# A change to a kernel

A Trainium2 kernel in Tile for eight cores. Each change is traced through the code before it is run; then its result is given, and at the end why.

## The inputs

From the reference program:

~~~python
D_MODEL = 1024
BATCH = 1
SEQ = 2048
DEPTH = 1
MIX_WIDTH = D_MODEL
SB_WIDTH = D_MODEL // 2
SB_HEADS = 8
SB_HEAD_DIM = SB_WIDTH // SB_HEADS
POOL_WIDTH = MIX_WIDTH - SB_WIDTH
POOL_WINDOWS = (2, 4, 8, 16)
POOL_GROUPS = len(POOL_WINDOWS)
POOL_GROUP_DIM = POOL_WIDTH // POOL_GROUPS
IN_WIDTH = 3 * SB_WIDTH + POOL_WIDTH
D_FF = -(-8 * D_MODEL // (3 * 256)) * 256
Q_BLOCK = 128
N_MOD = 6
EPS = 1e-6
kernel_name = "hybrid_stickbreak_pool_block"
_drawn_inputs = setup_float32
def setup_float32(seed: int = 0) -> dict:
    key = jax.random.key(0)
    ks = jax.random.split(key, 16)
    f32 = jnp.float32
    def nrm(k, shape, fan_in):
        return jax.random.normal(k, shape, f32) * fan_in ** -0.5
    def gain(k):
        return 1.0 + 0.05 * jax.random.normal(k, (DEPTH, D_MODEL), f32)
    return {
        "x": jax.random.normal(ks[0], (BATCH, SEQ, D_MODEL), f32),
        "c": jax.random.normal(ks[1], (BATCH, D_MODEL), f32),
        "w_cond": nrm(ks[2], (DEPTH, D_MODEL, N_MOD * D_MODEL), D_MODEL),
        "b_cond": 0.01 * jax.random.normal(ks[3], (DEPTH, N_MOD * D_MODEL), f32),
        "g_mix_pre": gain(ks[4]),
        "g_mix_post": gain(ks[5]),
        "w_in": nrm(ks[6], (DEPTH, D_MODEL, IN_WIDTH), D_MODEL),
        "w_pool": nrm(ks[7], (DEPTH, POOL_GROUPS, POOL_GROUP_DIM, POOL_GROUP_DIM), POOL_GROUP_DIM),
        "pool_scale": 1.0 + 0.1 * jax.random.normal(ks[8], (DEPTH, POOL_WIDTH), f32),
        "w_out": nrm(ks[9], (DEPTH, MIX_WIDTH, D_MODEL), MIX_WIDTH),
        "g_ffn_pre": gain(ks[10]),
        "g_ffn_post": gain(ks[11]),
        "w_gate": nrm(ks[12], (DEPTH, D_MODEL, D_FF), D_MODEL),
        "w_up": nrm(ks[13], (DEPTH, D_MODEL, D_FF), D_MODEL),
        "w_down": nrm(ks[14], (DEPTH, D_FF, D_MODEL), D_FF),
    }
def setup_float32(seed=0):
    import zlib
    import numpy as np
    out = dict(_drawn_inputs(seed))
    spreads = {}
    factors = {'b_cond': 3.724}
    for name, (base, spread) in spreads.items():
        noise = np.random.default_rng([zlib.crc32(name.encode()), seed]).standard_normal(out[name].shape)
        drawn = base * np.exp(spread * noise) if base else spread * noise
        out[name] = __import__('jax').numpy.asarray(drawn.astype(out[name].dtype))
    for name, factor in factors.items():
        out[name] = (out[name] * factor).astype(out[name].dtype)
    return out
def setup_inputs():
    return {k: jnp.asarray(v).astype(jnp.bfloat16) for k, v in setup_float32(0).items()}
~~~

## The kernel

This version passes the check below. Lines that stand in the diff are not repeated here, as marked.

~~~python
import numpy as np
import ml_dtypes
from concourse import mybir
import concourse.bass as bass
from concourse.masks import make_identity
A = mybir.AluOpType
F = mybir.ActivationFunctionType
AX = mybir.AxisListType
BF = mybir.dt.bfloat16
F32 = mybir.dt.float32
EPS = 1e-6
WINS = (2, 4, 8, 16)
NFF = 22
NKT = 8
def input_shard_spec():
    eight = ("core_a", "core_b", "hbm")
    return {"w_cond": (None, eight, None), "c": (None, eight)}
def _bands():
    main = np.zeros((8, 2, 128, 4, 128), np.float32)
    halo = np.zeros((8, 3, 128, 4, 128), np.float32)
    j = np.arange(128)
    for r in range(8):
        for c in range(2):
            t = c * 1024 + r * 128 + j
            for g, win in enumerate(WINS):
                cnt = np.minimum(t + 1, win).astype(np.float32)
                for i in range(128):
                    main[r, c, i, g] = np.where((i <= j) & (i > j - win), 1.0 / cnt, 0.0) - (i == j)
                for p in range(16):
                    row = np.where(p - 16 > j - win, 1.0 / cnt, 0.0)
                    if r > 0:
                        halo[r, c, (r - 1) * 16 + p, g] = row
                    elif c == 1:
                        halo[r, 2, 7 * 16 + p, g] = row
# ... lines 35 to 50 stand in the diff
            n = cc.remote_dma_broadcast_einops(dst, src, remote_sem=cc.sems[0], rearrange="R p S f -> S p R f")
            cc.wait_inc(cc.sems[0], n, acquire=[dst])
    with tc.sbuf_pool(name="sb", bufs=1) as sb, tc.psum_pool(name="ps", bufs=1) as ps:
        def pd():
            return ps.tile([128, 1024], F32, name="d", bufs=1)
# ... lines 56 to 64 stand in the diff
        win_t = regA[:, 0:16384].rearrange("p (k f) -> p k f", k=8)
        wc_t = regA[:, 16384:22528]
        wup = regA[:].rearrange("p (k f) -> p k f", k=8)
        wgate_t = sb.tile([128, 22528], BF, name="wgate")
        wgate = wgate_t[:].rearrange("p (k f) -> p k f", k=8)
        wout = sb.tile([128, 8, 1024], BF, name="wout")
        wpool = sb.tile([128, 4, 128], BF, name="wpool")
        xs = sb.tile([128, 2, 1024], BF, name="xs")
        band = sb.tile([128, 5, 4, 128], BF, name="band")
        ident = sb.tile([128, 128], BF, name="ident")
        onesb = sb.tile([128, 128], BF, name="onesb")
        onesf = sb.tile([128, 1], F32, name="onesf")
        nhalf = sb.tile([128, 1], F32, name="nhalf")
        maskb = sb.tile([128, 128], BF, name="maskb")
# ... lines 79 to 141 stand in the diff
                    nc.scalar.activation(hT[:, k], tp[:, k * 128:(k + 1) * 128], F.Identity, bias=sh[:, k:k + 1], scale=a[:, k:k + 1])
# ... lines 143 to 252 stand in the diff
                nc.tensor.matmul(pp[:, gs], lhsT=us[:, c, gs], rhs=band[:, c, g], start=True, stop=False, skip_group_check=True)
                if c == 0:
                    nc.tensor.matmul(pp[:, gs], lhsT=hal[:, 0, gs], rhs=band[:, 2, g], start=False, stop=True, skip_group_check=True)
                else:
                    nc.tensor.matmul(pp[:, gs], lhsT=hal[:, 1, gs], rhs=band[:, 3, g], start=False, stop=False, skip_group_check=True)
# ... lines 258 to 263 stand in the diff
                nc.tensor.matmul(py[:, gs], lhsT=wpool[:, g], rhs=pl[:, gs], start=True, stop=True, skip_group_check=True)
# ... lines 265 to 292 stand in the diff
                for k in range(8):
                    for q in range(4):
                        W = wgate if q < 2 else wup
# ... lines 296 to 329 stand in the diff
~~~

## The check

Each version is built for the chip and then run in the instruction-level simulator with its race detector on. The run must end, and the outputs must be finite and agree with the reference within bounds. A version can fail by a data race, a semaphore race, a deadlock, NaN or inf, wrong values, a read of memory that it has not written, or a refusal by the build. The simulator fills memory that was never written with NaN and refuses most reads of bytes that still belong to an earlier tile. Tile gives a tile its slot at its first write; tiles of one tag take their slots in the order in which the code first writes them, while other ready work may be reordered; a deadlock over slots is found when the kernel is built. The race detector takes semaphore waits and drains, with what follows from them, as order. Queue order serves between TensorE's matmuls and transposes, except in the row-tile case below; on another engine it does not order a compute instruction's write after an earlier compute instruction's read, whatever the distance. It also counts as data races, when nothing orders them, two engines on one PSUM bank and 32-partition quadrant, reads included; two matmuls from different row tiles of one tiling mode into one bank and quadrant; and two Pool instructions in which different Q7 cores both read or both write the same 16 partitions, the cores being counted from each operand's start partition. A wait on an engine's compute instruction covers its earlier compute instructions. Most reads of SBUF or PSUM bytes last written under another tensor's name are refused, padding included.

## Change 1, to the kernel above

~~~diff
--- before.py
+++ after.py
@@ -35,16 +35,20 @@
     t = np.concatenate([main, halo], axis=1).transpose(0, 2, 1, 3, 4).reshape(1024, 5 * 512)
     return np.ascontiguousarray(t.astype(ml_dtypes.bfloat16))
 def kernel(tc, ins, outs):
+    with tc.manual_schedule(engines={mybir.EngineType.PE, mybir.EngineType.Activation, mybir.EngineType.DVE, mybir.EngineType.Pool, mybir.EngineType.SP}):
+        _body(tc, ins, outs)
+def _body(tc, ins, outs):
     nc = tc.nc
     G = [list(range(8))]
     out = outs[0]
     x = ins["x"]
     w_in = ins["w_in"]
-    pid = nc.sync.partition_id()
     bands_d = nc.inline_tensor(_bands(), name="bands")
-    def ag(dst, src, pat):
+    def ag(dst, src, pat, between=None):
         with tc.collective(replica_groups=G, shared_outs=[dst], sems=1) as cc:
             n = cc.remote_dma_broadcast_einops(dst, src, remote_sem=cc.sems[0], repeat=pat)
+            if between is not None:
+                between()
             cc.wait_inc(cc.sems[0], n, acquire=[dst])
     def a2a(dst, src):
         with tc.collective(replica_groups=G, shared_outs=[dst], sems=1) as cc:
@@ -56,9 +60,9 @@
         def pg():
             return ps.tile([128, 512], F32, name="g", bufs=2)
         def pz():
-            return ps.tile([128, 512], F32, name="z", tag="z", bufs=3)
+            return ps.tile([128, 512], F32, name="z", bufs=2)
         def pt():
-            return ps.tile([128, 1024], BF, name="t", tag="z", bufs=3)
+            return ps.tile([128, 1024], BF, name="t", bufs=1)
         def pa():
             return ps.tile([128, 512], F32, name="av", bufs=1)
         regA = sb.tile([128, 22528], BF, name="regA")
@@ -79,63 +83,53 @@
         ccol = sb.tile([128, 1], BF, name="ccol")
         vrow = sb.tile([128, 128], BF, name="vrow")
         vcol = sb.tile([128, 128], F32, name="vcol")
-        nc.scalar.dma_start(out=ccol[:], in_=ins["c"][0, :].rearrange("(p o) -> p o", o=1))
-        nc.gpsimd.memset(vrow[:], 0.0)
+        rcv = [sb.tile([128, 8, 192], BF, name=f"rcv{c}") for c in range(2)]
+        kk = sb.tile([128, 2048], BF, name="kk")
+        us = sb.tile([128, 2, 512], BF, name="us")
+        hal = sb.tile([128, 2, 512], BF, name="hal")
+        scr = sb.tile([128, 1024], F32, name="scr")
+        mods = sb.tile([128, 48], F32, name="mods")
+        acol = sb.tile([128, 2, 8], F32, name="acol")
+        sc = sb.tile([128, 1], BF, name="sc")
+        sg0 = sb.tile([128, 1], F32, name="sg0")
+        nc.vector.memset(nhalf[:], -0.5)
+        nc.scalar.activation(sg0[:], nhalf[:], F.Sigmoid)
+        nc.vector.memset(onesb[:], 1.0)
+        nc.vector.memset(onesf[:], 1.0)
+        nc.vector.memset(vrow[:], 0.0)
+        make_identity(nc, ident[:])
+        nc.sync.dma_start(out=ccol[:], in_=ins["c"][0, :].rearrange("(p o) -> p o", o=1))
+        nc.sync.dma_start(out=wc_t[:, 0:1024], in_=ins["w_cond"][0, :, 0:1024])
+        nc.sync.dma_start(out=wc_t[:, 1024:2048], in_=ins["w_cond"][0, :, 1024:2048])
+        pid = nc.sync.partition_id()
+        nc.sync.dma_start(out=xs[:, 0], in_=x[0, bass.ds(pid * 128, 128), :])
         nc.scalar.dma_start(out=vrow[0:48, :], in_=ins["b_cond"][0, :].rearrange("(r f) -> r f", f=128))
         for i, n in enumerate(("g_mix_pre", "g_mix_post", "g_ffn_pre", "g_ffn_post")):
             nc.scalar.dma_start(out=vrow[48 + 8 * i:56 + 8 * i, :], in_=ins[n][0, :].rearrange("(r f) -> r f", f=128))
         nc.scalar.dma_start(out=vrow[80:84, :], in_=ins["pool_scale"][0, :].rearrange("(r f) -> r f", f=128))
-        nc.sync.dma_start(out=wc_t[:, 0:2048], in_=ins["w_cond"][0, :, 0:2048])
-        for c in range(2):
-            nc.sync.dma_start(out=xs[:, c], in_=x[0, bass.ds(pid * 128 + c * 1024, 128), :])
-        for k in range(8):
-            stg = sb.tile([128, 1024], BF, name="stg", bufs=2)
-            nc.sync.dma_start(out=stg[:], in_=w_in[0, k * 128:(k + 1) * 128, 0:1024])
-            nc.sync.dma_start(out=win_t[:, k, 1024:1536], in_=w_in[0, k * 128:(k + 1) * 128, 1024:1536])
-            nc.vector.tensor_copy(win_t[:, k, 0:1024].rearrange("p (h g f) -> p g h f", h=8, g=2), stg[:].rearrange("p (g h f) -> p g h f", g=2, h=8))
-        nc.sync.dma_start(out=win_t[:, :, 1536:2048], in_=w_in[0, :, 1536:2048].rearrange("(k p) f -> p k f", p=128))
-        nc.sync.dma_start(out=wc_t[:, 2048:6144], in_=ins["w_cond"][0, :, 2048:6144])
-        nc.sync.dma_start(out=band[:].rearrange("p a g f -> p (a g f)"), in_=bands_d[bass.ds(pid * 128, 128), :])
-        nc.sync.dma_start(out=wpool[:], in_=ins["w_pool"][0].rearrange("g k d -> k g d"))
-        nc.sync.dma_start(out=wout[:], in_=ins["w_out"][0].rearrange("(k p) f -> p k f", p=128))
-        make_identity(nc, ident[:])
-        nc.vector.memset(onesb[:], 1.0)
-        nc.vector.memset(onesf[:], 1.0)
-        nc.vector.memset(nhalf[:], -0.5)
-        nc.gpsimd.memset(maskb[:], 0.0)
-        nc.gpsimd.affine_select(maskb[:], maskb[:], [[-1, 128]], A.is_gt, -1e30, base=0, channel_multiplier=1)
-        def rstd_of(ms, name):
-            t = sb.tile([128, 1], F32, name=name, bufs=2)
-            nc.vector.tensor_scalar(t[:], ms, 1.0 / 1024, EPS, A.mult, A.add)
-            r = sb.tile([128, 1], F32, name=name + "r", bufs=2)
+        def load_win(k):
+            nc.sync.dma_start(out=win_t[:, k, 0:1536], in_=w_in[0, k * 128:(k + 1) * 128, 0:1536])
+        load_win(0)
+        load_win(1)
+        def ms_tile():
+            return sb.tile([128, 1], F32, name="ms", bufs=4)
+        def rstd_a(ms):
+            t = sb.tile([128, 1], F32, name="rt", bufs=2)
+            if len(ms) == 1:
+                nc.vector.tensor_scalar(t[:], ms[0], EPS, None, A.add)
+            else:
+                nc.vector.tensor_scalar(t[:], ms[0], ms[1], EPS, A.add, A.add)
+            return t
+        def rstd_b(t):
+            r = sb.tile([128, 1], F32, name="rr", bufs=2)
             nc.gpsimd.tensor_tensor(r[:], t[:], nhalf[:], A.pow)
             return r
-        sc = sb.tile([128, 1], BF, name="sc")
-        sg0 = sb.tile([128, 1], F32, name="sg0")
-        nc.scalar.activation(sg0[:], ccol[:], F.Sigmoid)
-        nc.vector.tensor_tensor(sc[:], ccol[:], sg0[:], A.mult)
-        vt = pt()
-        nc.tensor.transpose(vt[:, 0:128], vrow[:], ident[:])
-        nc.vector.tensor_copy(vcol[:], vt[:, 0:128])
-        mods = sb.tile([128, 48], F32, name="mods")
-        def mod_part(lo, hi, nm):
-            n = hi - lo
-            pm = pa()
-            for j in range(lo, hi):
-                nc.tensor.matmul(pm[:, j - lo:j - lo + 1], lhsT=wc_t[:, j * 128:(j + 1) * 128], rhs=sc[:], start=True, stop=True)
-            ms = sb.tile([128, n], F32, name=nm + "s")
-            nc.vector.tensor_copy(ms[:], pm[:, 0:n])
-            mg = sb.tile([128, 8, n], F32, name=nm + "g")
-            ag(mg[:], ms[:], "R p f -> S p R f")
-            nc.vector.tensor_reduce(mods[:, lo:hi], mg[:].rearrange("p r f -> p f r"), AX.X, A.add)
-            nc.vector.tensor_tensor(mods[:, lo:hi], mods[:, lo:hi], vcol[:, lo:hi], A.add)
-        mod_part(0, 16, "ma")
-        acol = sb.tile([128, 2, 8], F32, name="acol")
-        nc.vector.scalar_tensor_tensor(acol[:, 0], mods[:, 8:16], 1.0, vcol[:, 48:56], A.add, A.mult)
-        def norm_T(src_bf, a, sh, eng2):
+        def transp8(src_bf):
             tp = pt()
             for k in range(8):
                 nc.tensor.transpose(tp[:, k * 128:(k + 1) * 128], src_bf[:, k * 128:(k + 1) * 128], ident[:])
+            return tp
+        def evac_mod(tp, a, sh):
             hT = sb.tile([128, 8, 128], BF, name="hT", bufs=2)
             for k in range(8):
                 if k % 2 == 0:
@@ -143,110 +137,179 @@
                 else:
                     nc.vector.tensor_scalar(hT[:, k], tp[:, k * 128:(k + 1) * 128], a[:, k:k + 1], sh[:, k:k + 1], A.mult, A.add)
             return hT
-        scr = sb.tile([128, 1024], F32, name="scr")
-        rcv = [sb.tile([128, 8, 192], BF, name=f"rcv{c}") for c in range(2)]
-        kk = sb.tile([128, 2048], BF, name="kk")
-        nc.gpsimd.memset(kk[64:128, :], 0.0)
-        us = sb.tile([128, 2, 512], BF, name="us")
-        hal = sb.tile([128, 2, 512], BF, name="hal")
-        hTs = []
-        for c in range(2):
-            ms = sb.tile([128, 1], F32, name="ms", bufs=2)
-            nc.scalar.activation(scr[:], xs[:, c], F.Square, accum_out=ms[:])
-            r = rstd_of(ms[:], "rx")
+        nc.scalar.activation(sg0[:], ccol[:], F.Sigmoid)
+        nc.vector.tensor_tensor(sc[:], ccol[:], sg0[:], A.mult)
+        def mod_mm(lo, hi, tile):
+            for j in range(lo, hi):
+                nc.tensor.matmul(tile[:, j - lo:j - lo + 1], lhsT=wc_t[:, j * 128:(j + 1) * 128], rhs=sc[:], start=True, stop=True)
+        def mod_fin(lo, hi, mg):
+            nc.vector.tensor_reduce(mods[:, lo:hi], mg[:].rearrange("p r f -> p f r"), AX.X, A.add)
+            nc.vector.tensor_tensor(mods[:, lo:hi], mods[:, lo:hi], vcol[:, lo:hi], A.add)
+        pm = pa()
+        mod_mm(0, 16, pm)
+        msa = sb.tile([128, 16], F32, name="msa")
+        mga = sb.tile([128, 8, 16], F32, name="mga")
+        nc.vector.tensor_copy(msa[:], pm[:, 0:16])
+        nc.vector.tensor_copy(win_t[:, 2, 0:1], msa[:, 0:1])
+        for k in range(2, 4):
+            load_win(k)
+        nc.sync.dma_start(out=xs[:, 1], in_=x[0, bass.ds(pid * 128 + 1024, 128), :])
+        for k in range(4, 8):
+            load_win(k)
+        nc.sync.dma_start(out=win_t[:, 0:4, 1536:2048], in_=w_in[0, 0:512, 1536:2048].rearrange("(k p) f -> p k f", p=128))
+        nc.sync.dma_start(out=win_t[:, 4:8, 1536:2048], in_=w_in[0, 512:1024, 1536:2048].rearrange("(k p) f -> p k f", p=128))
+        for q in range(4):
+            nc.sync.dma_start(out=wc_t[:, 2048 + q * 1024:3072 + q * 1024], in_=ins["w_cond"][0, :, 2048 + q * 1024:3072 + q * 1024])
+        nc.sync.dma_start(out=band[:].rearrange("p a g f -> p (a g f)"), in_=bands_d[bass.ds(pid * 128, 128), :])
+        nc.sync.dma_start(out=wpool[:], in_=ins["w_pool"][0].rearrange("g k d -> k g d"))
+        for k in range(8):
+            nc.sync.dma_start(out=wout[:, k], in_=ins["w_out"][0, k * 128:(k + 1) * 128, :])
+        xns = []
+        def x_chain(c):
+            ms = ms_tile()
+            nc.scalar.activation(scr[:], xs[:, c], F.Square, scale=1.0 / 32, accum_out=ms[:])
+            r = rstd_b(rstd_a([ms[:]]))
             xn = sb.tile([128, 1024], BF, name="xn", bufs=1)
             nc.vector.tensor_scalar(xn[:], xs[:, c], r[:], None, A.mult)
-            hTs.append(norm_T(xn, acol[:, 0], mods[:, 0:8], None))
-        for c in range(2):
-            hT = hTs[c]
+            xns.append(xn)
+        ag(mga[:], msa[:], "R p f -> S p R f", between=lambda: x_chain(0))
+        vt = pt()
+        nc.tensor.transpose(vt[:, 0:128], vrow[:], ident[:])
+        nc.vector.tensor_copy(vcol[:], vt[:, 0:128])
+        tp0 = transp8(xns[0])
+        mod_fin(0, 16, mga)
+        nc.vector.scalar_tensor_tensor(acol[:, 0], mods[:, 8:16], 1.0, vcol[:, 48:56], A.add, A.mult)
+        hT0 = evac_mod(tp0, acol[:, 0], mods[:, 0:8])
+        nc.gpsimd.memset(maskb[:], 0.0)
+        nc.gpsimd.affine_select(maskb[:], maskb[:], [[-1, 128]], A.is_gt, -1e30, base=0, channel_multiplier=1)
+        nc.gpsimd.memset(kk[64:128, 0:1024], 0.0)
+        x_chain(1)
+        NM = 3
+        mbuf = [sb.tile([128, 513], F32, name=f"m{i}") for i in range(NM)]
+        pbuf = [sb.tile([128, 513], F32, name=f"P{i}") for i in range(3)]
+        for i in range(NM):
+            nc.vector.memset(mbuf[i][:, 512:513], 1.0)
+        def proj_units(c, hT):
             qk = pd()
             vp = pg()
             for k in range(8):
                 for h in range(8):
-                    nc.tensor.matmul(qk[:, h * 128:(h + 1) * 128],
-                                     lhsT=win_t[:, k, h * 128:(h + 1) * 128],
+                    nc.tensor.matmul(qk[:, h * 128:(h + 1) * 128], lhsT=win_t[:, k, h * 128:(h + 1) * 128],
                                      rhs=hT[:, k], start=(k == 0 and h % 4 == 0), stop=(k == 7), skip_group_check=True)
                 nc.tensor.matmul(vp[:], lhsT=hT[:, k], rhs=win_t[:, k, 1024:1536], start=(k == 0), stop=(k == 7))
+                yield
             snd = sb.tile([128, 8, 192], BF, name="snd", bufs=1)
-            nc.scalar.copy(snd[:, 0:4, 0:128], qk[:, 0:512].rearrange("p (h t) -> p h t", h=4))
-            nc.vector.tensor_copy(snd[:, 4:8, 0:128], qk[:, 512:1024].rearrange("p (h t) -> p h t", h=4))
+            sv = snd[:].rearrange("p (a b) f -> p b a f", b=2)
+            qv = qk[:].rearrange("p (g a t) -> p g a t", g=2, a=4)
+            for b in range(2):
+                nc.scalar.copy(sv[0:64, b, :, 0:128], qv[64 * b:64 * b + 64, 0])
+                nc.vector.tensor_copy(sv[64:128, b, :, 0:128], qv[64 * b:64 * b + 64, 1])
             nc.vector.tensor_copy(snd[:, :, 128:192], vp[:].rearrange("p (h f) -> p h f", h=8))
             a2a(rcv[c][:], snd[:])
             nc.scalar.copy(kk[0:64, c * 1024:(c + 1) * 1024].rearrange("p (r t) -> p r t", r=8), rcv[c][64:128, :, 0:128])
-            up = pg()
-            for k in range(8):
-                nc.tensor.matmul(up[:], lhsT=hT[:, k], rhs=win_t[:, k, 1536:2048], start=(k == 0), stop=(k == 7))
-            nc.scalar.copy(us[:, c], up[:])
-        ag(hal[:], us[112:128, :, :], "R p c f -> S (R p) c f")
-        mod_part(16, 48, "mb")
-        nc.vector.scalar_tensor_tensor(acol[:, 1], mods[:, 32:40], 1.0, vcol[:, 64:72], A.add, A.mult)
+            yield
+        def u_units(hTs):
+            for c in range(2):
+                up = pg()
+                for k in range(8):
+                    nc.tensor.matmul(up[:], lhsT=hTs[c][:, k], rhs=win_t[:, k, 1536:2048], start=(k == 0), stop=(k == 7))
+                    if k % 2 == 1:
+                        yield
+                nc.vector.tensor_copy(us[:, c], up[:])
+            ag(hal[:], us[112:128, :, :], "R p c f -> S (R p) c f")
+            yield
         gg = []
-        for i, (mo, go) in enumerate(((16, 56), (40, 72))):
-            gc = sb.tile([128, 8], F32, name=f"gc{i}")
-            nc.vector.tensor_tensor(gc[:], mods[:, mo:mo + 8], vcol[:, go:go + 8], A.mult)
-            gp = pd()
-            for k in range(8):
-                dg = sb.tile([128, 128], BF, name="dg", bufs=2)
-                nc.vector.tensor_scalar(dg[:], ident[:], gc[:, k:k + 1], None, A.mult)
-                nc.tensor.matmul(gp[:, k * 128:(k + 1) * 128], lhsT=onesb[:], rhs=dg[:], start=True, stop=True, skip_group_check=True)
-            g = sb.tile([128, 1024], BF, name=f"gg{i}")
-            nc.scalar.copy(g[:], gp[:])
-            gg.append(g)
-        for lo in range(0, 2816, 512):
-            hi = min(lo + 512, 2816)
-            nc.sync.dma_start(out=wgate[:, :, lo:hi], in_=ins["w_gate"][0, :, lo:hi].rearrange("(k p) f -> p k f", p=128))
-            nc.sync.dma_start(out=wup[:, :, lo:hi], in_=ins["w_up"][0, :, lo:hi].rearrange("(k p) f -> p k f", p=128))
-        NM = 3
-        mbuf = [sb.tile([128, 513], F32, name=f"m{i}") for i in range(NM)]
-        pbuf = [sb.tile([128, 513], F32, name=f"P{i}") for i in range(4)]
-        for i in range(NM):
-            nc.vector.memset(mbuf[i][:, 512:513], 1.0)
-        cnt = [0]
-        def attention(c):
-            av = pa()
-            snd2 = sb.tile([128, 8, 64], BF, name="snd2", bufs=1)
-            rcv2 = sb.tile([128, 8, 64], BF, name="rcv2", bufs=1)
-            for i in range(8):
-                L = (c * 8 + i + 1) * 128
-                nb = L // 128
-                prev = None
-                for j in range((L - 1) // 512, -1, -1):
-                    lo, hi = j * 512, min(j * 512 + 512, L)
-                    n = hi - lo
-                    diag = hi == L
-                    z = pz()
-                    nc.tensor.matmul(z[:, 0:n], lhsT=rcv[c][:, i, 0:128], rhs=kk[:, lo:hi], start=True, stop=not diag, skip_group_check=True)
-                    if diag:
-                        nc.tensor.matmul(z[:, n - 128:n], lhsT=ident[:], rhs=maskb[:], start=False, stop=True, skip_group_check=True)
-                    q = cnt[0]
-                    cnt[0] += 1
-                    m = mbuf[q % NM]
-                    P = pbuf[q % 4]
-                    o = 512 - n
-                    nc.scalar.activation(m[:, o:512], z[:, 0:n], F.Sigmoid, scale=-0.125)
-                    nc.vector.tensor_tensor_scan(P[:, o:513][:, ::-1], m[:, o:513][:, ::-1], onesf[:].to_broadcast([128, n + 1]),
-                                                 1.0 if prev is None else prev, A.mult, A.mult)
-                    prev = P[:, o:o + 1]
-                    w = sb.tile([128, 512], BF, name="w", bufs=3)
-                    nc.gpsimd.tensor_tensor(w[:, 0:n], P[:, o + 1:513], P[:, o:512], A.subtract)
-                    tp = pt()
-                    for b in range(n // 128):
-                        nc.tensor.transpose(tp[:, b * 128:(b + 1) * 128], w[:, b * 128:(b + 1) * 128], ident[:])
-                    wT = sb.tile([128, 512], BF, name="wT", bufs=3)
-                    if q % 2 == 0:
-                        nc.scalar.copy(wT[:, 0:n], tp[:, 0:n])
-                    else:
-                        nc.vector.tensor_copy(wT[:, 0:n], tp[:, 0:n])
-                    for b in range(n // 128):
-                        sblk = lo // 128 + b
-                        nc.tensor.matmul(av[:, i * 64:(i + 1) * 64], lhsT=wT[:, b * 128:(b + 1) * 128],
-                                         rhs=rcv[sblk // 8][:, sblk % 8, 128:192],
-                                         start=(diag and b == 0), stop=(j == 0 and b == n // 128 - 1), skip_group_check=True)
-            nc.vector.tensor_copy(snd2[:].rearrange("p i f -> p (i f)"), av[:])
-            a2a(rcv2[:], snd2[:])
-            return rcv2
-        def mixer(c, rcv2):
-            mixT = sb.tile([128, 8, 128], BF, name="mixT", bufs=1)
+        def mods_b():
+            pm = pg()
+            mod_mm(16, 48, pm)
+            msb = sb.tile([128, 32], F32, name="msb")
+            mgb = sb.tile([128, 8, 32], F32, name="mgb")
+            nc.vector.tensor_copy(msb[:], pm[:, 0:32])
+            yield
+            ag(mgb[:], msb[:], "R p f -> S p R f")
+            mod_fin(16, 48, mgb)
+            nc.vector.scalar_tensor_tensor(acol[:, 1], mods[:, 32:40], 1.0, vcol[:, 64:72], A.add, A.mult)
+            yield
+            for i, (mo, go) in enumerate(((16, 56), (40, 72))):
+                gc = sb.tile([128, 8], F32, name=f"gc{i}")
+                nc.vector.tensor_tensor(gc[:], mods[:, mo:mo + 8], vcol[:, go:go + 8], A.mult)
+                gp = pd()
+                for k in range(8):
+                    dg = sb.tile([128, 128], BF, name="dg", bufs=2)
+                    nc.vector.tensor_scalar(dg[:], ident[:], gc[:, k:k + 1], None, A.mult)
+                    nc.tensor.matmul(gp[:, k * 128:(k + 1) * 128], lhsT=onesb[:], rhs=dg[:], start=True, stop=True, skip_group_check=True)
+                    if k % 4 == 3:
+                        yield
+                g = sb.tile([128, 1024], BF, name=f"gg{i}")
+                nc.scalar.copy(g[:], gp[:])
+                gg.append(g)
+        pieces = []
+        for tb in range(16):
+            L = (tb + 1) * 128
+            top = (L - 1) // 512
+            for j in range(top, -1, -1):
+                lo, hi = j * 512, min(j * 512 + 512, L)
+                pieces.append(dict(tb=tb, lo=lo, n=hi - lo, diag=hi == L, first=j == top, last=j == 0))
+        NC0 = sum(p["tb"] < 8 for p in pieces)
+        NP = len(pieces)
+        avt = {}
+        def att_z(q):
+            p = pieces[q]
+            tb, lo, n = p["tb"], p["lo"], p["n"]
+            z = pz()
+            nc.tensor.matmul(z[:, 0:n], lhsT=rcv[tb // 8][:, tb % 8, 0:128], rhs=kk[:, lo:lo + n], start=True, stop=not p["diag"], skip_group_check=True)
+            if p["diag"]:
+                nc.tensor.matmul(z[:, n - 128:n], lhsT=ident[:], rhs=maskb[:], start=False, stop=True, skip_group_check=True)
+            m = mbuf[q % NM]
+            P = pbuf[q % 3]
+            o = 512 - n
+            nc.scalar.activation(m[:, o:512], z[:, 0:n], F.Sigmoid, scale=-0.125)
+            nc.vector.tensor_tensor_scan(P[:, o:513][:, ::-1], m[:, o:513][:, ::-1], onesf[:].to_broadcast([128, n + 1]),
+                                         1.0 if p["first"] else pieces[q - 1]["carry"], A.mult, A.mult)
+            p["carry"] = P[:, o:o + 1]
+            p["w"] = w = sb.tile([128, 512], BF, name="w", bufs=5)
+            nc.gpsimd.tensor_tensor(w[:, 0:n], P[:, o + 1:513], P[:, o:512], A.subtract)
+        def att_T(q):
+            p = pieces[q]
+            n = p["n"]
+            tp = pt()
+            for b in range(n // 128):
+                nc.tensor.transpose(tp[:, b * 128:(b + 1) * 128], p["w"][:, b * 128:(b + 1) * 128], ident[:])
+            p["wT"] = wT = sb.tile([128, 512], BF, name="wT", bufs=3)
+            if q % 4 == 1:
+                nc.vector.tensor_copy(wT[:, 0:n], tp[:, 0:n])
+            else:
+                nc.scalar.copy(wT[:, 0:n], tp[:, 0:n])
+        def att_av(q):
+            p = pieces[q]
+            tb, lo, n = p["tb"], p["lo"], p["n"]
+            c, i = tb // 8, tb % 8
+            if c not in avt:
+                avt[c] = pa()
+            for b in range(n // 128):
+                sblk = lo // 128 + b
+                nc.tensor.matmul(avt[c][:, i * 64:(i + 1) * 64], lhsT=p["wT"][:, b * 128:(b + 1) * 128],
+                                 rhs=rcv[sblk // 8][:, sblk % 8, 128:192],
+                                 start=(p["first"] and b == 0), stop=(p["last"] and b == n // 128 - 1), skip_group_check=True)
+        LT, LA = 3, 4
+        snd2s = {}
+        def att_done(c):
+            snd2s[c] = sb.tile([128, 8, 64], BF, name="snd2", bufs=1)
+            nc.vector.tensor_copy(snd2s[c][:].rearrange("p i f -> p (i f)"), avt[c][:])
+        def att_steps():
+            for s in range(NP + LA):
+                if s < NP:
+                    att_z(s)
+                if 0 <= s - LT < NP:
+                    att_T(s - LT)
+                if 0 <= s - LA < NP:
+                    att_av(s - LA)
+                    if s - LA == NC0 - 1:
+                        att_done(0)
+                    if s - LA == NP - 1:
+                        att_done(1)
+                yield s
+        def pool_units(c, mixT):
             pp = pg()
             for g in range(4):
                 gs = slice(g * 128, (g + 1) * 128)
@@ -258,6 +321,7 @@
                     nc.tensor.matmul(pp[:, gs], lhsT=hal[:, 0, gs], rhs=band[:, 4, g], start=False, stop=True, skip_group_check=True)
             pl = sb.tile([128, 512], BF, name="pl", bufs=1)
             nc.vector.tensor_copy(pl[:], pp[:])
+            yield
             py = pg()
             for g in range(4):
                 gs = slice(g * 128, (g + 1) * 128)
@@ -265,28 +329,55 @@
             for g in range(4):
                 gs = slice(g * 128, (g + 1) * 128)
                 nc.vector.tensor_scalar(mixT[:, 4 + g], py[:, gs], vcol[:, 80 + g:81 + g], None, A.mult)
+            yield
+        res = {}
+        def mixer_units(c):
+            mixT = sb.tile([128, 8, 128], BF, name="mixT", bufs=1)
+            yield from pool_units(c, mixT)
+            yield "mx"
+            mx = [pg(), pg()]
+            def mm(ks):
+                for k in ks:
+                    for h in range(2):
+                        nc.tensor.matmul(mx[h][:], lhsT=mixT[:, k], rhs=wout[:, k, h * 512:(h + 1) * 512],
+                                         start=(k == 4), stop=(k == 3))
+            mm((4, 5))
+            yield
+            mm((6, 7))
+            yield "attn"
+            rcv2 = sb.tile([128, 8, 64], BF, name="rcv2", bufs=1)
+            a2a(rcv2[:], snd2s[c][:])
+            yield
             tp = pt()
             for k in range(4):
                 nc.tensor.transpose(tp[:, k * 128:(k + 1) * 128], rcv2[:, 2 * k:2 * k + 2, :].rearrange("p a f -> p (a f)"), ident[:])
             nc.scalar.copy(mixT[:, 0:4].rearrange("p k t -> p (k t)"), tp[:, 0:512])
-            mx = pd()
-            for k in (4, 5, 6, 7, 0, 1, 2, 3):
-                for h in range(2):
-                    nc.tensor.matmul(mx[:, h * 512:(h + 1) * 512], lhsT=mixT[:, k], rhs=wout[:, k, h * 512:(h + 1) * 512],
-                                     start=(k == 4), stop=(k == 3))
+            yield
+            mm((0, 1))
+            mm((2, 3))
             x1 = sb.tile([128, 1024], F32, name=f"x1{c}")
-            ms = sb.tile([128, 1], F32, name="ms", bufs=2)
-            nc.scalar.activation(scr[:], mx[:], F.Square, accum_out=ms[:])
-            r = rstd_of(ms[:], "rm")
-            nc.vector.scalar_tensor_tensor(x1[:], mx[:], r[:], gg[0][:], A.mult, A.mult)
+            ms = [ms_tile(), ms_tile()]
+            for h in range(2):
+                nc.scalar.activation(scr[:, h * 512:(h + 1) * 512], mx[h][:], F.Square, scale=1.0 / 32, accum_out=ms[h][:])
+            r = rstd_b(rstd_a([ms[0][:], ms[1][:]]))
+            yield
+            for h in range(2):
+                hs = slice(h * 512, (h + 1) * 512)
+                nc.vector.scalar_tensor_tensor(x1[:, hs], mx[h][:], r[:], gg[0][:, hs], A.mult, A.mult)
             nc.vector.tensor_tensor(x1[:], x1[:], xs[:, c], A.add)
-            ms2 = sb.tile([128, 1], F32, name="ms", bufs=2)
-            nc.scalar.activation(scr[:], x1[:], F.Square, accum_out=ms2[:])
-            r2 = rstd_of(ms2[:], "rf")
+            yield
+            ms2 = ms_tile()
+            nc.scalar.activation(scr[:], x1[:], F.Square, scale=1.0 / 32, accum_out=ms2[:])
+            r2 = rstd_b(rstd_a([ms2[:]]))
             xn = sb.tile([128, 1024], BF, name="xn", bufs=1)
             nc.vector.tensor_scalar(xn[:], x1[:], r2[:], None, A.mult)
-            return x1, norm_T(xn, acol[:, 1], mods[:, 24:32], None)
-        def ffn(c, x1, h2T):
+            yield
+            tp = transp8(xn)
+            h2T = evac_mod(tp, acol[:, 1], mods[:, 24:32])
+            res[c] = (x1, h2T)
+            yield
+        def ffn_units(c):
+            x1, h2T = res[c]
             hff = sb.tile([128, NFF, 128], BF, name="hff", bufs=1)
             for j in range(NFF // 2):
                 gu = pg()
@@ -296,34 +387,104 @@
                         f = (2 * j + q % 2) * 128
                         nc.tensor.matmul(gu[:, q * 128:(q + 1) * 128], lhsT=W[:, k, f:f + 128], rhs=h2T[:, k],
                                          start=(k == 0 and q == 0), stop=(k == 7), skip_group_check=True)
+                    if k % 2 == 1 and k < 7:
+                        yield
                 sg = sb.tile([128, 256], F32, name="sg", bufs=2)
-                nc.scalar.activation(sg[:], gu[:, 0:256], F.Sigmoid)
-                nc.vector.tensor_tensor(sg[:], sg[:], gu[:, 0:256], A.mult)
+                if c == 0:
+                    nc.scalar.activation(sg[:], gu[:, 0:256], F.Sigmoid)
+                    nc.vector.tensor_tensor(sg[:], sg[:], gu[:, 0:256], A.mult)
+                else:
+                    nc.scalar.activation(sg[:], gu[:, 0:256], F.Silu)
                 nc.vector.tensor_tensor(hff[:, 2 * j:2 * j + 2].rearrange("p a t -> p (a t)"), sg[:], gu[:, 256:512], A.mult)
+                yield
+            gu_done[0] = 1
             dn = pd()
             for f in range(NFF):
-                if f % 2 == 0:
-                    wd = sb.tile([128, 2, 1024], BF, name="wd", bufs=3)
-                    nc.sync.dma_start(out=wd[:], in_=ins["w_down"][0, f * 128:(f + 2) * 128, :].rearrange("(a p) d -> p a d", p=128))
+                wd = wd_tiles.pop(0)
                 for h in range(2):
-                    nc.tensor.matmul(dn[:, h * 512:(h + 1) * 512], lhsT=hff[:, f], rhs=wd[:, f % 2, h * 512:(h + 1) * 512],
+                    nc.tensor.matmul(dn[:, h * 512:(h + 1) * 512], lhsT=hff[:, f], rhs=wd[:, h * 512:(h + 1) * 512],
                                      start=(f == 0), stop=(f == NFF - 1))
-            ms = sb.tile([128, 1], F32, name="ms", bufs=2)
-            nc.scalar.activation(scr[:], dn[:], F.Square, accum_out=ms[:])
-            r = rstd_of(ms[:], "ro")
+                yield
+            ms = ms_tile()
+            nc.scalar.activation(scr[:], dn[:], F.Square, scale=1.0 / 32, accum_out=ms[:])
+            r = rstd_b(rstd_a([ms[:]]))
+            yield
             nc.vector.scalar_tensor_tensor(scr[:], dn[:], r[:], gg[1][:], A.mult, A.mult)
             nc.vector.tensor_tensor(xs[:, c], scr[:], x1[:], A.add)
-            return xs[:, c]
-        def gather(c, o):
+            yield
+        def gather(c):
             ga = wgate_t[:, c * 8192:(c + 1) * 8192].rearrange("p (r f) -> p r f", r=8)
-            ag(ga, o, "R p f -> S p R f")
+            ag(ga, xs[:, c], "R p f -> S p R f")
             for h in range(4):
                 nc.scalar.dma_start(out=out[0, c * 1024 + h * 256:c * 1024 + (h + 1) * 256, :].rearrange("(r p) f -> p r f", p=128), in_=ga[:, h * 2:(h + 1) * 2])
-        r0 = attention(0)
-        x10, h0 = mixer(0, r0)
-        r1 = attention(1)
-        o0 = ffn(0, x10, h0)
-        x11, h1 = mixer(1, r1)
-        o1 = ffn(1, x11, h1)
-        gather(0, o0)
-        gather(1, o1)
+        def take(g, n=1):
+            v = None
+            for _ in range(n):
+                try:
+                    v = next(g)
+                except StopIteration:
+                    return "end"
+            return v
+        def drain(g):
+            while take(g) != "end":
+                pass
+        p0 = proj_units(0, hT0)
+        take(p0, 3)
+        tp1 = transp8(xns[1])
+        hT1 = evac_mod(tp1, acol[:, 0], mods[:, 0:8])
+        drain(p0)
+        nc.gpsimd.memset(kk[64:128, 1024:2048], 0.0)
+        p1 = proj_units(1, hT1)
+        take(p1, 3)
+        att = att_steps()
+        uu = u_units([hT0, hT1])
+        mb = mods_b()
+        early = [(p1, 1)] * 7 + [(uu, 2)] * 6 + [(mb, 2)] * 20
+        wd_tiles = []
+        gu_done = [0]
+        def ffn_loads():
+            for lo in range(0, 2816, 256):
+                for W, nm in ((wgate, "w_gate"), (wup, "w_up")):
+                    for kq in range(4):
+                        nc.sync.dma_start(out=W[:, 2 * kq:2 * kq + 2, lo:lo + 256],
+                                          in_=ins[nm][0, kq * 256:(kq + 1) * 256, lo:lo + 256].rearrange("(k p) f -> p k f", p=128))
+            for c in range(2):
+                for f in range(NFF):
+                    wd = sb.tile([128, 1024], BF, name="wd", bufs=6)
+                    nc.sync.dma_start(out=wd[:], in_=ins["w_down"][0, f * 128:(f + 1) * 128, :])
+                    wd_tiles.append(wd)
+        m0 = mixer_units(0)
+        f0 = None
+        ei = 0
+        done_m0 = False
+        for s in att:
+            while ei < len(early):
+                g, n = early[ei]
+                ei += 1
+                if take(g, n) != "end":
+                    break
+            else:
+                if not wd_tiles:
+                    ffn_loads()
+                if not done_m0:
+                    if s >= NC0 + LA + 1 or s < NC0 + LA - 3:
+                        if take(m0) == "end":
+                            done_m0 = True
+                else:
+                    if f0 is None:
+                        f0 = ffn_units(0)
+                    take(f0, 3)
+        m1 = mixer_units(1)
+        while True:
+            v = take(m1)
+            if v == "end":
+                break
+            if v == "mx":
+                while gu_done[0] == 0 and take(f0) != "end":
+                    pass
+            else:
+                take(f0, 2)
+        drain(f0)
+        drain(ffn_units(1))
+        gather(0)
+        gather(1)
~~~

### Trace

1. The diff in order.
   - `manual_schedule` over five engines wraps `_body`; `ag` gains a `between` callback.
   - PSUM tags: `z` and `t` are split into `z` bufs=2 and `t` bufs=1.
   - Set-up: `vrow` memset moves to VectorE, `pid` moves later, `stg` is removed, `win_t` is loaded unpermuted, and `load_win(2)` is gated by a one-column copy.
   - Norm: `rstd_a`/`rstd_b` with `scale=1.0 / 32`.
   - Projection: `snd` is filled through `sv`/`qv`; projection, u, mods and attention become generators.
   - Attention: `pbuf` 3, `w` 5, lags `LT, LA = 3, 4`.
   - Mixer: `mx` becomes two `g` tiles.
   - FFN: `Silu` for c=1, `wd` one row block with bufs=6, all weights queued by `ffn_loads`.
   - A driver interleaves everything.

2. PSUM. `d` takes 2 banks, `g` 2, `z` 2, `t` 1 (1024 bf16 is 2 KiB) and `av` 1. That is 8 banks, which fits exactly.

3. SBUF. Removed: `stg` 4096 bytes, one `pbuf` of 2052 bytes (2080 padded). Added: two `w` slots, 2048 bytes, and two `ms` slots. `wd` goes from 3×4096 to 6×2048, the same 12288. A sum of the visible tiles comes to 206944 bytes against about 208 KiB, and the total shrank. It fits.

4. Head layout. Does the unpermuted `win_t` still deliver q and k per head? Column block h of `qk` now holds q heads 2h and 2h+1 for h<4, and k heads for h>=4. `qv` splits this as g (q or k), a (pair), t. `sv` is `"p (a b) f -> p b a f"`, so slot 2a+b. `sv[0:64, b, :, 0:128]` takes `qv[64 * b:64 * b + 64, 0]`, which is q of head 2a+b; `sv[64:128, b]` takes k of the same head. `kk[0:64]` still comes from `rcv[c][64:128]`, and its upper half is zeroed by two Pool memsets before use. The layout is right. ScalarE reads g=0 (first bank) and VectorE g=1 (second bank), so no bank is shared.

5. Accumulation. `start=(k == 0 and h % 4 == 0)` clears each bank once, and the other three blocks find clear bits and overwrite, as the Trainium skill's PSUM page describes. The two `mx` tiles each have their own bank, with k=4 first and k=3 last. `av` starts a new column range only after the previous tb finished, so clearing its bits costs nothing.

6. Norm values. Square of x/32 summed gives the mean of squares, and `rstd_a` adds EPS. For two halves, `tensor_scalar(t, ms0, ms1, EPS, add, add)` sums both. VectorE takes one pointer scalar and one immediate. `nhalf` is written before the Pool `pow`. Values agree.

7. Gate. `tensor_copy(win_t[:, 2, 0:1], msa[:, 0:1])` writes bytes that `load_win(2)` then overwrites; Tile orders the write pair. SP waits there for `msa`, which needs `ccol` and `wc_t[:, 0:2048]`, both already queued on SP. No cycle.

8. Driver trips. tb 0..3 give 4 pieces and tb 4..7 give 8, so NC0=12; tb 8..15 give 12+16, so NP=40 and s runs 0..43. `p1` has nine yields, three taken beforehand, so s=0..5 finish it and `a2a(rcv[1])` is emitted at s=5. The first reader of rcv[1] is `att_z(12)` at s=12. `uu` has nine yields: s=6..9 take eight and s=10 ends it, then starts `mb`. `mb` has six yields over s=10..12, and at s=13 it appends the second `gg` and ends.

9. At s=13 the `else` runs `ffn_loads`. `wup` overlays `win_t` and `wc_t` in `regA`; their last readers, `u_units` and `mod_mm(16, 48)`, were emitted at s<=10, so the overwrite waits on earlier instructions.

10. Is `snd2s[0]` set before the mixer reads it? At s=13 neither `s >= 17` nor `s < 13` holds. `att_done(0)` comes at s=15 and `m0` starts at s=17, reaching the a2a at s=22. `m0` ends at s=28. `f0` runs s=29..43 with 45 yields: 44 for gate/up, then `gu_done` and f=0 of `dn`. `att_done(1)` at s=43 reuses `snd2` after the a2a of s=22. Closed.

11. Slots under program order. `w(s)` needs the slot of `w(s-5)`, transposed at step s-2. `wT` lives one step. P of q-3 was read by its subtract and by scan q-2, both emitted earlier. Each `t` tile is emptied in the unit that fills it, except `tp0` and `tp1`, which are emptied before the next `pt()`. `avt[1]` is first written at s=16, after `att_done(0)`. `hT` with two slots: hT0 and hT1 are last read in `u_units`, before h2T.

12. The `g` tag: `mx` holds both slots from the fourth to the ninth unit of the mixer. In `m0` nothing else takes `pg()` then. In `m1`, `"mx"` forces `gu_done`, already 1, and `f0` then uses only `dn`. No slot deadlock. After the loop, ten `take(f0, 2)` calls reach f=20; the `rr`, `rt` and `ms` of f0 come in `drain(f0)`, so they do not interleave with those of `m1`.

13. `wd`: 44 loads are queued on SP with 6 slots, so the seventh waits for TensorE matmuls emitted later. Does SP block something TensorE needs? All gate/up loads precede the `wd` loads on SP, and no later printed SP DMA exists; output stores use `nc.scalar`. The cycle would need the mixer's a2a to be issued or awaited on SP. The helpers name no engine, so that cannot be settled from the printed lines. 44 pops match 44 tiles, and `if not wd_tiles` never fires twice, since 43 remain at the loop's end.

14. FFN and gather. `Silu` is a listed ScalarE function and equals x·sigmoid(x). `sg` is then multiplied by `gu[:, 256:512]` from the same bank; Tile serialises the two engines. `scr` is scratch after each accumulating Square, and its real use in `f0` is written and read in one unit. `gather` overwrites `wgate_t` only after `ffn_units(1)`, with `shared_outs` carrying the peers' readiness as in the earlier collectives.

15. Pool. The kk memsets start at partition 64 on both calls and touch disjoint columns; `maskb` memset and `affine_select` share a start partition. `ag(..., between=...)` places only the local `x_chain(0)`, which touches neither `mga` nor `msa`.

16. Weighing. No certain fault was found. The riskiest new access is the seventh `wd` load held on SP ahead of its releasing matmul; it closes because every weight that TensorE needs earlier stands before it on SP and later stores stand on ScalarE. The remaining doubt is a deadlock through the collectives' unnamed engine. The forecast is a pass.

Verdict before the run: it passes the check (chance of passing: 73 in 100).

### Result

The version passed the check.

## Why change 1 passed

A near version deadlocked:

~~~text
concourse.bass_interp.DeadlockException: Deadlock detected!
Tile d_1933 (needed by I-1934, InstMatmult from kernel.py::340) is waiting for a slot of tag 'd' (without tag= or offset=, a tile's tag is its name) of pool 'ps' (bufs=1); all of that tag's slots are held by d_1885.
Tile wd_504 (needed by I-505, InstDMACopy from kernel.py::446) is waiting for a slot of tag 'wd' (without tag= or offset=, a tile's tag is its name) of pool 'sb' (bufs=6); all of that tag's slots are held by wd_492, wd_494, wd_496, wd_498, wd_500, wd_502.
If the tiles on a line above must be live at the same time, raise bufs= for their tag or give some of them another tag.
[cut]
~~~

From that version to this one (the hunks that bear on the fault; 4 others are left out):

~~~diff
--- before.py
+++ after.py
@@ -334,9 +335,10 @@
             mixT = sb.tile([128, 8, 128], BF, name="mixT", bufs=1)
             yield from pool_units(c, mixT)
-            mx = pd()
+            yield "mx"
+            mx = [pg(), pg()]
             def mm(ks):
                 for k in ks:
                     for h in range(2):
-                        nc.tensor.matmul(mx[:, h * 512:(h + 1) * 512], lhsT=mixT[:, k], rhs=wout[:, k, h * 512:(h + 1) * 512],
+                        nc.tensor.matmul(mx[h][:], lhsT=mixT[:, k], rhs=wout[:, k, h * 512:(h + 1) * 512],
                                          start=(k == 4), stop=(k == 3))
             mm((4, 5))
@@ -355,14 +357,17 @@
             mm((2, 3))
             x1 = sb.tile([128, 1024], F32, name=f"x1{c}")
-            ms = ms_tile()
-            nc.scalar.activation(scr[:], mx[:], F.Square, accum_out=ms[:])
-            r = rstd_b(rstd_a(ms[:]))
-            yield
-            nc.vector.scalar_tensor_tensor(x1[:], mx[:], r[:], gg[0][:], A.mult, A.mult)
+            ms = [ms_tile(), ms_tile()]
+            for h in range(2):
+                nc.scalar.activation(scr[:, h * 512:(h + 1) * 512], mx[h][:], F.Square, scale=1.0 / 32, accum_out=ms[h][:])
+            r = rstd_b(rstd_a([ms[0][:], ms[1][:]]))
+            yield
+            for h in range(2):
+                hs = slice(h * 512, (h + 1) * 512)
+                nc.vector.scalar_tensor_tensor(x1[:, hs], mx[h][:], r[:], gg[0][:, hs], A.mult, A.mult)
             nc.vector.tensor_tensor(x1[:], x1[:], xs[:, c], A.add)
             yield
             ms2 = ms_tile()
-            nc.scalar.activation(scr[:], x1[:], F.Square, accum_out=ms2[:])
-            r2 = rstd_b(rstd_a(ms2[:]))
+            nc.scalar.activation(scr[:], x1[:], F.Square, scale=1.0 / 32, accum_out=ms2[:])
+            r2 = rstd_b(rstd_a([ms2[:]]))
             xn = sb.tile([128, 1024], BF, name="xn", bufs=1)
             nc.vector.tensor_scalar(xn[:], x1[:], r2[:], None, A.mult)
@@ -393,4 +398,5 @@
                 nc.vector.tensor_tensor(hff[:, 2 * j:2 * j + 2].rearrange("p a t -> p (a t)"), sg[:], gu[:, 256:512], A.mult)
                 yield
+            gu_done[0] = 1
             dn = pd()
             for f in range(NFF):
@@ -435,15 +441,17 @@
         mb = mods_b()
         early = [(p1, 1)] * 7 + [(uu, 2)] * 6 + [(mb, 2)] * 20
-        for lo in range(0, 2816, 256):
-            for W, nm in ((wgate, "w_gate"), (wup, "w_up")):
-                for kq in range(4):
-                    nc.sync.dma_start(out=W[:, 2 * kq:2 * kq + 2, lo:lo + 256],
-                                      in_=ins[nm][0, kq * 256:(kq + 1) * 256, lo:lo + 256].rearrange("(k p) f -> p k f", p=128))
         wd_tiles = []
-        for c in range(2):
-            for f in range(NFF):
-                wd = sb.tile([128, 1024], BF, name="wd", bufs=6)
-                nc.sync.dma_start(out=wd[:], in_=ins["w_down"][0, f * 128:(f + 1) * 128, :])
-                wd_tiles.append(wd)
+        gu_done = [0]
+        def ffn_loads():
+            for lo in range(0, 2816, 256):
+                for W, nm in ((wgate, "w_gate"), (wup, "w_up")):
+                    for kq in range(4):
+                        nc.sync.dma_start(out=W[:, 2 * kq:2 * kq + 2, lo:lo + 256],
+                                          in_=ins[nm][0, kq * 256:(kq + 1) * 256, lo:lo + 256].rearrange("(k p) f -> p k f", p=128))
+            for c in range(2):
+                for f in range(NFF):
+                    wd = sb.tile([128, 1024], BF, name="wd", bufs=6)
+                    nc.sync.dma_start(out=wd[:], in_=ins["w_down"][0, f * 128:(f + 1) * 128, :])
+                    wd_tiles.append(wd)
         m0 = mixer_units(0)
         f0 = None
@@ -457,4 +465,6 @@
                     break
             else:
+                if not wd_tiles:
+                    ffn_loads()
                 if not done_m0:
                     if s >= NC0 + LA + 1 or s < NC0 + LA - 3:
@@ -466,6 +476,13 @@
                     take(f0, 3)
         m1 = mixer_units(1)
-        while take(m1) != "end":
-            take(f0, 2)
+        while True:
+            v = take(m1)
+            if v == "end":
+                break
+            if v == "mx":
+                while gu_done[0] == 0 and take(f0) != "end":
+                    pass
+            else:
+                take(f0, 2)
         drain(f0)
         drain(ffn_units(1))
~~~

The place that could most easily have broken is the interleaving of `m1` with a half-emitted `f0`. `dn = pd()` takes the only `d` slot and keeps it until the last norm of `f0`, which comes in `drain(f0)`, after `m1`. The rule, from the message, is that a tile waits while its tag's slots are held.

In the near version `mx = pd()`. Counting its units, `f0` had emitted f=0 to 7 of `dn` when `m1` reached `mm((4, 5))`. Counting names from d_1885 (16 `dn` matmuls, the end of attention, the pool units) lands on d_1933 and I-1934. So d_1885 is `dn` and d_1933 the second mixer's `mx`. Its matmul stood on TensorE before the remaining `dn` matmuls, which the norm that frees `d` needs. The `wd` line follows: eight blocks read, so the six held are likely f=8 to 13, and wd_504 f=14.

Here `mx = [pg(), pg()]` needs no `d`. `yield "mx"` with `gu_done` keeps `gu = pg()` from wanting a slot while `mx` holds both; `gu_done` is already 1 there.

The near version also queued its `wup` loads before the rest of `p1`, `u_units` and `mod_mm(16, 48)` read the same `regA` bytes; `ffn_loads` mends that order. That version deadlocked, so what the order does to the values was not shown.

On a chip. No chip run of this version is shown, and a pass in the simulator leaves that open.

The trace in hindsight. One step is false, without consequence: step 8 calls `att_z(12)` the first reader of `rcv[1]`, but the `nc.scalar.copy` into `kk` in `proj_units` reads it at s=5, right after the a2a. Step 12 decided it: both `mx` tiles lie on `g`, and `f0` by then uses only `dn`. It did not add that `m1` therefore asks for no `d` tile while `dn` is open; such a request is the fault of the near version. The recount agrees: eleven mixer yields, 45 `f0` yields by s=43, twenty more during `m1`, 206944 bytes, eight banks.

Step 13 left a cycle through the collective's engine open. The pass shows that the simulator meets none; moreover `cc.wait_inc` by default executes nothing and holds no engine. Step 14 guessed that `shared_outs` carries the peers' readiness; the printed lines do not show how. Step 16 named `wd` as the riskiest access, whereas `d` was the tighter one.

To carry over. When generators are interleaved under a manual schedule, list for each tag with one slot the tile still open at every switch, and check that the other generator asks for none of that tag before the first one's last reader is emitted.
